# A change to a kernel

A Trainium2 kernel in Tile. Each change is traced through the code before it is run; then its result is given, and at the end why.

## The inputs

From the reference program:

~~~python
D_MODEL = 1024
BATCH = 1
SEQ = 256
DEPTH = 2
CHUNK = 128
EPS = 1e-6
A_GROUPS = 4
A_GROUP_DIM = 128
A_WIDTH = A_GROUPS * A_GROUP_DIM
B_HEADS = 4
B_KEY_DIM = 64
B_VAL_DIM = 128
B_QK_WIDTH = B_HEADS * B_KEY_DIM
B_V_WIDTH = B_HEADS * B_VAL_DIM
B_GATE_RANK = 16
B_GATE_NORMALIZER = 16.0
EVEN_SPLITS = (A_WIDTH, A_WIDTH, B_QK_WIDTH, B_QK_WIDTH, B_GATE_RANK, B_V_WIDTH, B_V_WIDTH)
EVEN_IN = sum(EVEN_SPLITS)
EVEN_MIX_WIDTH = A_WIDTH + B_V_WIDTH
C_HEADS = 16
C_HEAD_DIM = 64
C_WIDTH = C_HEADS * C_HEAD_DIM
ODD_SPLITS = (C_WIDTH, C_WIDTH, C_WIDTH, C_WIDTH, C_HEADS)
ODD_IN = sum(ODD_SPLITS)
D_FF_DENSE = 2816
N_EXPERTS = 8
TOP_K = 2
D_FF_EXPERT = 3584
N_EVEN = (DEPTH + 1) // 2
N_ODD = DEPTH // 2
kernel_name = "hybrid_gmlp_gla_fox_moe_trunk"
_drawn_inputs = setup_inputs
def setup_inputs(seed: int = 0) -> dict:
    key = jax.random.key(seed)
    ks = iter(jax.random.split(key, 32))
    f32 = jnp.float32
    def nrm(shape, scale):
        return jax.random.normal(next(ks), shape, f32) * scale
    def gain(shape):
        return 1.0 + 0.05 * jax.random.normal(next(ks), shape, f32)
    d = D_MODEL
    return {
        "x": jax.random.normal(next(ks), (BATCH, SEQ, d), f32),
        "even_norm_mix": gain((N_EVEN, d)),
        "even_w_in": nrm((N_EVEN, d, EVEN_IN), d ** -0.5),
        "even_gate_up": nrm((N_EVEN, B_GATE_RANK, B_QK_WIDTH), B_GATE_RANK ** -0.5),
        "even_gate_bias": nrm((N_EVEN, B_QK_WIDTH), 0.1),
        "even_w_s": nrm((N_EVEN, A_GROUPS, CHUNK, CHUNK), CHUNK ** -0.5),
        "even_b_s": 1.0 + 0.1 * jax.random.normal(next(ks), (N_EVEN, A_GROUPS, CHUNK), f32),
        "even_ln_g": gain((N_EVEN, A_WIDTH)),
        "even_ln_b": nrm((N_EVEN, A_WIDTH), 0.02),
        "even_head_g": gain((N_EVEN, B_HEADS, B_VAL_DIM)),
        "even_w_o": nrm((N_EVEN, EVEN_MIX_WIDTH, d), EVEN_MIX_WIDTH ** -0.5),
        "even_norm_ffn": gain((N_EVEN, d)),
        "even_ffn_w1": nrm((N_EVEN, d, D_FF_DENSE), d ** -0.5),
        "even_ffn_w3": nrm((N_EVEN, d, D_FF_DENSE), d ** -0.5),
        "even_ffn_w2": nrm((N_EVEN, D_FF_DENSE, d), D_FF_DENSE ** -0.5),
        "odd_norm_mix": gain((N_ODD, d)),
        "odd_w_in": nrm((N_ODD, d, ODD_IN), d ** -0.5),
        "odd_forget_bias": 2.0 + 0.5 * jax.random.normal(next(ks), (N_ODD, C_HEADS), f32),
        "odd_q_g": gain((N_ODD, C_HEAD_DIM)),
        "odd_k_g": gain((N_ODD, C_HEAD_DIM)),
        "odd_w_o": nrm((N_ODD, C_WIDTH, d), C_WIDTH ** -0.5),
        "odd_norm_ffn": gain((N_ODD, d)),
        "odd_router": nrm((N_ODD, d, N_EXPERTS), d ** -0.5),
        "odd_exp_w1": nrm((N_ODD, N_EXPERTS, d, D_FF_EXPERT), d ** -0.5),
        "odd_exp_w3": nrm((N_ODD, N_EXPERTS, d, D_FF_EXPERT), d ** -0.5),
        "odd_exp_w2": nrm((N_ODD, N_EXPERTS, D_FF_EXPERT, d), D_FF_EXPERT ** -0.5),
        "final_norm": gain((d,)),
    }
def setup_inputs(seed=0):
    import zlib
    import numpy as np
    out = dict(_drawn_inputs(seed))
    spreads = {}
    factors = {'even_ln_b': 3.491, 'odd_q_g': 4.599, 'odd_k_g': 4.676}
    for name, (base, spread) in spreads.items():
        noise = np.random.default_rng([zlib.crc32(name.encode()), seed]).standard_normal(out[name].shape)
        drawn = base * np.exp(spread * noise) if base else spread * noise
        out[name] = __import__('jax').numpy.asarray(drawn.astype(out[name].dtype))
    for name, factor in factors.items():
        out[name] = (out[name] * factor).astype(out[name].dtype)
    return out
~~~

## The kernel

This version passes the check below. Parts that the changes do not touch are left out, as marked.

~~~python
import numpy as np
from contextlib import ExitStack
import concourse.bass as bass
import concourse.tile as tile
from concourse import mybir
from concourse.bass import ds
F32 = mybir.dt.float32
F32R = mybir.dt.float32r
BF16 = mybir.dt.bfloat16
U32 = mybir.dt.uint32
I32 = mybir.dt.int32
AF = mybir.ActivationFunctionType
OP = mybir.AluOpType
AX = mybir.AxisListType
D = 1024
# ... lines 16 to 18 left out
ND = 4
LATE = (12, 3)
AT = 7
FL = 9
# ... lines 23 to 29 stand in the diff
    "even_w_in": ((1536, 128), (1024, 512), (512, 512), (1552, 512), (0, 512), (2064, 512)),
    "even_w_o": ((0, 512), (512, 512)),
    "even_ffn_w1": ((0, 256),) + tuple((c, 512) for c in range(256, 2816, 512)),
    "even_ffn_w3": ((0, 256),) + tuple((c, 512) for c in range(256, 2816, 512)),
# ... lines 34 to 53 left out
        tt = (r // m) * 2 * m + m + r % m
# ... lines 55 to 61 left out
def body(tc, A, out):
    nc = tc.nc
    V, S, T, G = nc.vector, nc.scalar, nc.tensor, nc.gpsimd
    ctx = ExitStack()
    with ctx:
        perm = ctx.enter_context(tc.tile_pool(name="perm", bufs=1))
        rawp = ctx.enter_context(tc.tile_pool(name="rawp", bufs=RAW_A))
        sp = ctx.enter_context(tc.tile_pool(name="sp", bufs=SPB))
        sm = ctx.enter_context(tc.tile_pool(name="sm", bufs=2))
# ... lines 71 to 74 left out
            return psum.tile([128, 512], F32, name="mm", tag=mm_tags[-1], bufs=1)
        def P_tr():
            return psum.tile([128, 512], F32, name="tr", tag="tr", bufs=2)
        def P_y():
            return psum.tile([128, 512], F32, name="y", tag="y", bufs=2)
        big = ctx.enter_context(tc.tile_pool(name="big", bufs=1))
# ... lines 81 to 90 left out
        small = perm.tile([128, 3], F32, name="small")
# ... lines 92 to 102 left out
        class Slot:
            def __init__(self, pool, tag):
                self.pool, self.tag = pool, tag
            def tile(self, shape, dtype, name, tag):
                return self.pool.tile(shape, dtype, name=name, tag=self.tag)
        raws = [rawp] * RAW_A
        count, once = [0], {}
# ... lines 110 to 114 left out
            r = src.tile([128, 2048], F32, name="raw", tag="raw")
# ... lines 116 to 141 left out
        def split(rs):
# ... lines 143 to 155 left out
        queue = {}
        def q(op, /, *a, **k):
            with ExitStack() as st:
                for i in queue.values():
                    st.enter_context(tc.issue_after(i))
                r = op(*a, **k)
            queue[r.ins.engine] = r.ins
            return r
# ... lines 164 to 188 left out
        def to_T(src, n, dst_h, dst_l, d0):
            pt = P_tr()
# ... lines 191 to 196 left out
        def rms(tt, g, after=None, h=None):
# ... lines 198 to 210 left out
        def first_norm(mx, src, wsrc):
# ... lines 212 to 217 left out
            raw = load(wsrc)[0]
# ... lines 219 to 222 left out
            gp, pt = [P_y(), P_y()], {}
# ... lines 224 to 232 left out
            def turn(tt, c):
                pt[tt, c] = P_tr() if len(pt) < 2 else P_mm()
                for j in range(4):
                    q(T.transpose, pt[tt, c][:, j * 128:(j + 1) * 128],
                      h[tt][:, (c * 4 + j) * 128:(c * 4 + j + 1) * 128], ident)
            def part(tt, c, i):
                d = [t[:, c * 4:c * 4 + 4, tt * 128:(tt + 1) * 128] for t in hT]
                pv = pt[tt, c].rearrange("p (j t) -> p j t", j=4)
                if i:
                    q(V.tensor_sub, d[1], pv, d[0].bitcast(F32))
                else:
                    q(S.activation, d[0], pv, AF.Copy)
# ... lines 245 to 280 left out
        def norm_T(g):
            hh = perm.tile([128, 8, 256], F32R, name="hTh", tag="hTh")
            hl = perm.tile([128, 8, 256], F32R, name="hTl", tag="hTl")
# ... lines 284 to 310 left out
        def proj_T_g(aT, rs, sink, nb=4):
# ... lines 312 to 324 left out
        def drain(g):
            for _ in g:
                pass
        def weave(mains, side):
            wait = 0
            for m in mains:
                for _ in m:
                    while side is not None and wait <= 0:
                        wait = next(side, None)
                        if wait is None:
                            side = None
                    wait = (wait or 0) - 1
            if side is not None:
                drain(side)
        def proj(*a, **k):
            drain(proj_g(*a, **k))
        def proj_T(*a, **k):
            drain(proj_T_g(*a, **k))
        def logsig(pool, dst, z, n, bias=0.0):
# ... lines 344 to 365 left out
        def gated(ps1, ps3, n, pool=None):
            nonlocal last_silu
            s1 = (pool or sm).tile([128, 512], F32, name="s1", tag="s1", bufs=2)[:, :n]
            last_silu = S.activation(s1, ps1, AF.Silu)
            V.tensor_mul(s1, ps3, s1)
            return s1
        def dense_ffn(aT, fp, norm):
            w1, w3, w2 = "even_ffn_w1", "even_ffn_w3", A["even_ffn_w2"][0]
            F = w2.shape[0]
            fs = [(0, F % 512)] * (F % 512 > 0) + [(f0, 512) for f0 in range(F % 512, F, 512)]
            def turn(s1, n):
                res = []
                for tt in range(2):
                    fh = fp.tile([128, 4, 128], F32R, name="fh", tag="fh", bufs=2)
                    fl = fp.tile([128, 4, 128], F32R, name="fl", tag="fl", bufs=2)
                    to_T(s1[tt], n // 128, fh, fl, 0)
                    res.append((fh, fl))
                return res
# ... lines 384 to 397 left out
            prev = None
            for i, (f0, n) in enumerate(fs):
                p1, p3 = {}, {}
# ... lines 401 to 407 left out
                if prev is not None:
                    fT = turn(prev[0], prev[2])
                drain(g1)
                if prev is not None:
                    down(prev[1], prev[2], fT)
                drain(g3)
                prev = ([gated(p1[tt], p3[tt], n, fp) for tt in range(2)], f0, n)
            return down(prev[1], prev[2], turn(prev[0], prev[2]), norm)
        def even_mixer(mx):
# ... lines 417 to 458 left out
            drain(qk)
# ... lines 460 to 468 left out
            st = mx.tile([128, 2, 256], F32, name="state")
# ... lines 470 to 472 left out
            def linear_attention():
# ... lines 474 to 511 left out
                pt = P_tr()
# ... lines 513 to 572 left out
            def sink_v(tt, ps):
                gv = sm.tile([128, 512], F32, name="gv", tag="s1", bufs=2)
# ... lines 575 to 627 left out
        def odd_mixer(hT, mx, slots, dram):
# ... lines 629 to 638 left out
            def sink_qk(dst, scale, c):
                def f(tt, ps):
# ... lines 641 to 649 left out
                    def turn():
                        pt = P_tr()
                        for j in range(4):
                            T.transpose(pt[:, j * 128:(j + 1) * 128], n[:, j * 128:(j + 1) * 128], ident)
                        pv = pt.rearrange("p (j t) -> p j t", j=4)
                        dv = dst[:, c * 4:(c + 1) * 4, tt * 128:(tt + 1) * 128]
                        if scale is None:
                            S.activation(dv, pv, AF.Copy)
                        else:
                            V.tensor_scalar(dv, pv, scale, None, op0=OP.mult)
# ... lines 660 to 667 left out
            pt = P_tr()
# ... lines 669 to 702 left out
            rs = mx.tile([128, 2, 16], F32, name="rs", tag="sel")
            oall = slots[4].tile([128, 2, D], F32, name="oall", tag="raw")
            lp = slots[6].tile([128, 4, 512], F32, name="lp", tag="raw")
            turns = [0, 0]
# ... lines 707 to 731 left out
            def turn_p(lg):
                pt = P_tr()
# ... lines 734 to 739 left out
            def values(tt, hs, pT, po):
                for j, h in enumerate(hs):
                    for sb in range(tt + 1):
                        T.matmul(po[:, (h % 8) * 64:(h % 8 + 1) * 64],
                                 pT[:, (j * (tt + 1) + sb) * 128:(j * (tt + 1) + sb + 1) * 128],
                                 v[:, sb, h * 64:(h + 1) * 64], start=sb == 0, stop=sb == tt)
# ... lines 746 to 784 left out
            last = proj_g(hT, wcols(win, 3584, 512), sink_og(1), tt_outer=True)
# ... lines 786 to 796 left out
        def moe(mp):
            ew1, ew3, ew2 = (A[f"odd_exp_w{i}"] for i in (1, 3, 2))
            FC = ew1.shape[1]
            def w_of(e, f):
                return tuple(w[e, f].rearrange("p (k n) -> p k n", k=k)
                             for w, k in ((ew1, 8), (ew3, 8), (ew2, 4)))
# ... lines 803 to 807 left out
            hn = [sm.tile([128, D], F32, name="hn", tag="h") for _ in range(2)]
# ... lines 809 to 816 left out
            pos = mp.tile([128, 2, 8], F32, name="pos")
            pp = [P_y(), P_y()]
            iota = cst[:, C_IOTA:C_IOTA + 128]
            iota_s = cst[:, C_STRICT:C_STRICT + 128]
            first = w_of(0, 0)
            l1, l3 = load(first[0]), load(first[1])
# ... lines 823 to 825 left out
            rs = mp.tile([128, 2], F32, name="rs2")
            pt, pl = {}, {}
# ... lines 828 to 854 left out
            def hi_w(i):
                wh = sp.tile([128, 1024], F32R, name="wh", tag="wh").rearrange("p (k n) -> p k n", k=2)
                wl = sp.tile([128, 1024], F32R, name="wl", tag="wl").rearrange("p (k n) -> p k n", k=2)
                q(S.activation, wh, l1[i // 2][:, (i % 2) * 2:(i % 2) * 2 + 2], AF.Copy)
                w1.append((wh, wl))
            def lo_w(i):
                for j in range(2):
                    q(V.tensor_sub, w1[i][1][:, j], l1[i // 2][:, (i % 2) * 2 + j], w1[i][0][:, j].bitcast(F32))
# ... lines 863 to 869 left out
            def top(tt):
                yield q(V.tensor_reduce, lg[:, tt], pl[tt].rearrange("p (a e) -> p e a", a=2),
                        axis=AX.X, op=OP.add)
                yield q(V.max, v8[:, tt], lg[:, tt])
                yield q(V.max_index, i8[:, tt], v8[:, tt], lg[:, tt])
                yield q(V.tensor_copy, f8[:, tt], i8[:, tt, 0:2])
                yield q(V.tensor_scalar, oh[:, tt], iota_e, f8[:, tt, 0:1], None, op0=OP.is_equal)
                yield q(V.scalar_tensor_tensor, maskb[:, tt], iota_e, f8[:, tt, 1:2], oh[:, tt],
                        op0=OP.is_equal, op1=OP.add)
            def place(tt):
                if tt:
                    q(T.matmul, pp[1][:, 0:8], cb[:, 128:256], maskb[:, 0], start=True, stop=False)
                q(T.matmul, pp[tt][:, 0:8], cb[:, 0:128], maskb[:, tt], start=tt == 0, stop=True)
            def select(tt):
                yield q(V.scalar_tensor_tensor, mask[:, tt], iota_e, f8[:, tt, 1:2], oh[:, tt],
# ... lines 885 to 899 stand in the diff
                for k in range(ND):
                    a, w = tsl(hT, k, tt), [v[:, k % 2] for v in w1[k // 2]]
                    q(T.matmul, pl["d", tt], a[i == 1], w[i == 2], start=i + k == 0,
# ... lines 903 to 919 stand in the diff
            square(1, 0); hi_w(1)
            turn_h(0, 0); turn_h(0, 1)
            hi_h(0, 0); square(1, 1); hi_h(0, 1)
            dense(0, 0)
            lo_h(0, 0); rstd(1); lo_h(0, 1)
            dense(0, 1)
# ... lines 926 to 928 left out
            lo_w(1)
            dense(0, 2)
            hi_h(1, 0); hi_h(1, 1); lo_h(1, 0); lo_h(1, 1)
            drain(top(0))
            route(1, 0); route(1, 1)
            fs = big.tile([128, 2, 512], F32, name="fs", tag="b0")
            hi_d(0)
            place(0); dense(1, 0); dense(1, 1)
# ... lines 937 to 951 stand in the diff
                q(V.reciprocal, w1, w1)
                q(V.tensor_mul, ex, ex, w1)
                q(V.tensor_sub, gt, mask, oh)
                q(V.tensor_mul, gt, gt, ex[:, :, None].to_broadcast([128, 2, 8]))
                for tt in range(2):
                    q(V.scalar_tensor_tensor, gt[:, tt], oh[:, tt], w1[:, tt:tt + 1], gt[:, tt],
                      op0=OP.mult, op1=OP.add)
                pc = P_tr()[:, 0:8]
                for tt in range(2):
                    q(T.matmul, pc, cb[:, 128:256], maskb[:, tt], start=tt == 0, stop=tt == 1)
                B = [128, 8, 8]
                cnt, key, rank = (mp.tile([128, 8], F32, name=n) for n in ("cnt", "key", "rank"))
                t3, own = (cst[:, C_ONES + c:C_ONES + c + 64].rearrange("p (a b) -> p a b", a=8)
# ... lines 965 to 971 stand in the diff
                q(V.tensor_tensor, own, rank[:, None, :].to_broadcast(B), iota_e[:, :, None].to_broadcast(B),
                  op=OP.is_equal)
                def pick(dst, src):
                    q(V.tensor_mul, t3, own, src[:, None, :].to_broadcast(B))
                    q(V.tensor_reduce, dst, t3, axis=AX.X, op=OP.add)
                order = mp.tile([128, 8], F32, name="order")
                pick(order, iota_e)
                q(V.tensor_copy, oint, order)
                gr = mp.tile([128, 2, 8], F32, name="gr")
                for tt in range(2):
                    pick(posr[:, tt], pos[:, tt])
                    pick(gr[:, tt], gt[:, tt])
                q(S.activation, gs[:, :, :, 0], gr, AF.Copy)
                q(V.tensor_sub, gs[:, :, :, 1], gr, gs[:, :, :, 0].bitcast(F32))
                q(V.tensor_scalar, cap, rank, float(NB), -64.0, op0=OP.is_ge, op1=OP.mult)
                q(V.tensor_scalar, cap, cap, 128.0, None, op0=OP.add)
                left = mp.tile([128, 8], F32, name="left")
# ... lines 989 to 995 stand in the diff
            posr = mp.tile([128, 2, 8], F32, name="posr")
# ... lines 997 to 1003 stand in the diff
                    lo = mp.tile([128, D], F32R, name="lo")
                else:
                    t = mp.tile([128, 2, D], F32R, name="hl", tag="hl")
                    hi, lo = t[:, 0], t[:, 1]
                q(S.activation, hi, hn[tt], AF.Copy)
                q(V.tensor_sub, lo, hn[tt], hi.bitcast(F32))
                hp.append((hi, lo))
            def side_of(par):
                return [b[:, :, par * 128:(par + 1) * 128] for b in xb]
            class Job:
                def __init__(self, w_of, posm, gate, small=False):
                    self.w_of, self.posm, self.gate, self.small = w_of, posm, gate, small
                    self.mate = None
            def gather(jobs, iotas, par):
                n = len(jobs)
                sel = mp.tile([128, 2, 256], F32R, name="sel", tag="sel")
                for i, job in enumerate(jobs):
                    job.sel = sel[:, :, i * 128:(i + 1) * 128]
                    for tt in range(2):
                        q(V.tensor_scalar, job.sel[:, tt], iotas[i], job.posm[:, tt], None, op0=OP.is_equal)
                yield
                xh, xl = jobs[0].cur = side_of(par)
                if n == 2:
                    jobs[1].cur = few_at(0, 512, "xs").rearrange("p (k t) -> p k t", k=8)
                w = 128 * n
                m = 512 // w
                for k0 in range(0, 8, m):
                    pg = P_tr()
                    for k in range(k0, k0 + m):
                        for t in range(4):
                            q(T.matmul, pg[:, (k - k0) * w:(k - k0 + 1) * w],
                              hp[t % 2][t // 2][:, k * 128:(k + 1) * 128], sel[:, t % 2, 0:w], start=t == 0, stop=t == 3)
                    yield
                    pv = pg.rearrange("p (j t) -> p j t", j=m)
                    ks = slice(k0, k0 + m)
                    q(S.activation, xh[:, ks], pv[:, :, 0:128], AF.Copy)
                    q(V.tensor_sub, xl[:, ks], pv[:, :, 0:128], xh[:, ks].bitcast(F32))
                    if n == 2:
# ... lines 1042 to 1048 stand in the diff
                for tt in range(2):
                    q(T.matmul, pb[:, 256:258], job.sel[:, tt], job.gate[:, tt], start=tt == 0, stop=tt == 1)
                yield
                if job.small:
                    job.sT = few_at(1536, 256, "sT")
# ... lines 1054 to 1065 stand in the diff
                    job.yb = big.tile([128, 2, 2, 512], F32R, name="yb", tag="b0")
                    for c, y in enumerate(job.y):
                        q(S.activation, job.yb[:, 0, c], y, AF.Copy, scale=job.gv)
                        q(V.scalar_tensor_tensor, job.yb[:, 1, c], y, job.gv, job.yb[:, 0, c].bitcast(F32),
                          op0=OP.mult, op1=OP.subtract)
                        yield
            def spread(job, ps, c, tt):
                ts = slice(tt * 128, (tt + 1) * 128)
                if job.small:
                    r = slice(c * 64, c * 64 + 64)
                    q(T.matmul, ps, job.sT[r, ts], job.yb[r], start=True, stop=True)
                    return
                for i in range(2):
                    q(T.matmul, ps, job.sT[:, ts], job.yb[:, i, c], start=i == 0, stop=i == 1)
            def add_to(job, cs, tt):
                pss = [P_tr() if c else P_mm() for c in cs] if job.small else [P_mm()]
                for c, ps in zip(cs, pss):
                    spread(job, ps, c, tt)
                yield
                for c, ps in zip(cs, pss):
                    q(V.tensor_add, x[:, tt, half(c)], x[:, tt, half(c)], ps)
            def scatter(job):
                return [add_to(job, cs, tt) for cs in (((0, 1),) if job.small else ((0,), (1,)))
                        for tt in range(2)]
# ... lines 1090 to 1101 stand in the diff
                    if (kind, st) not in raw:
                        job, f = steps[st]
                        raw[kind, st] = load(job.w_of(f)["ACB".index(kind)], (kind, st) == ("B", n - 1))
                    src = raw[kind, st][j // 2]
                    m = src.shape[1] // 2
                    return src[:, (j % 2) * m:(j % 2 + 1) * m]
                def is_small(t):
                    return steps[t[1]][0].small
                def ahead():
                    while state["split"] < len(seq):
                        kind, st, j = t = seq[state["split"]]
                        if is_small(t):
                            if state["split"] >= state["mm"] + SMALL_AHEAD:
                                break
                            quarter_of(kind, st, j)
                            state["split"] += 1
                            continue
                        ready = sum(not is_small(u) for u in seq[state["mm"]:state["split"]])
                        if ready >= (SPB if state["mm"] < len(seq) - LATE[0] else LATE[1]):
                            break
                        state["split"] += 1
                        src = quarter_of(kind, st, j)
                        m = src.shape[1]
                        wh = sp.tile([128, 1024], F32R, name="wh", tag="wh").rearrange("p (k n) -> p k n", k=m)
                        wl = sp.tile([128, 1024], F32R, name="wl", tag="wl").rearrange("p (k n) -> p k n", k=m)
                        q(S.activation, wh, src, AF.Copy)
                        q(V.tensor_sub, wl, src, wh.bitcast(F32))
                        wq[kind, st, j] = (wh, wl)
                def quarter(kind, st, j, ps, a, start, stop):
                    job = steps[st][0]
                    if job.small:
# ... lines 1133 to 1142 left out
                        state["mm"] += 1
                        return
                    wh, wl = wq.pop((kind, st, j))
                    if kind == "B":
                        prods = [(c, j, w[:, 0, half(c)], i) for w, i in ((wh, 0), (wl, 0), (wh, 1))
                                 for c in range(2)]
                        if stop:
                            prods.sort(key=lambda t: t[0])
                    else:
                        prods = ([(0, 2 * j + m, wh[:, m], i) for m in range(2) for i in range(2)] +
                                 [(0, 2 * j + m, wl[:, m], 0) for m in range(2)])
                    for t, (c, k, w, i) in enumerate(prods):
                        of = [p[0] for p in prods]
                        q(T.matmul, ps[c], a[i][:, k], w, start=start and c not in of[:t],
# ... lines 1157 to 1174 stand in the diff
                        work = later if state["open"] or not urgent else urgent
                        if next(work[0], "end") is None:
                            state["open"] = work is later
                            return
                        if work is later:
                            work.pop(0)
                            if state["open"]:
                                state["open"] = False
                                return
                        else:
                            work.pop(0)
                def downs(st, fT):
                    job, f = steps[st]
                    if f == 0:
                        job.y = [psum.tile([128, 512], F32, name="ys", tag="m3", bufs=1)] if job.small \
                            else [P_y(), P_y()]
                    for j in range(4):
                        quarter("B", st, j, job.y, fT, f == 0 and j == 0, f == FC - 1 and j == 3)
                        yield j
                        ahead()
# ... lines 1195 to 1201 stand in the diff
                        if first and i == 0 and j < ND // 2:
                            if j:
# ... lines 1204 to 1260 stand in the diff
                    close(job)
                else:
                    drain(evict(job))
                    for g in scatter(job):
                        drain(g)
            def turn(s1, small, dst=None):
                pf = P_tr()
                m = 2 if small else 4
                for j in range(m):
                    q(T.transpose, pf[:, j * 128:(j + 1) * 128], s1[:, j * 128:(j + 1) * 128], ident)
                if small:
                    t = few_at(1024, 256, "fTs").rearrange("p (k t) -> p k t", k=4)
                    q(S.activation, t.rearrange("p (h c) t -> p c h t", h=2),
                      pf[:, 0:256].rearrange("p (c h t) -> p c h t", c=2, h=2), AF.Copy)
                    return t
                if dst is None:
                    t = sm.tile([128, 2, 4, 128], F32R, name="fT", tag="gain", bufs=1)
                    dst = t[:, 0], t[:, 1]
                pv = pf.rearrange("p (j t) -> p j t", j=4)
                q(S.activation, dst[0], pv, AF.Copy)
                q(V.tensor_sub, dst[1], pv, dst[0].bitcast(F32))
                return dst
            def close(job):
# ... lines 1284 to 1286 left out
                drain(evict(job))
# ... lines 1288 to 1295 left out
                def put(tt, c):
                    q(V.scalar_tensor_tensor, hf[:, tt, half(c)], x[:, tt, half(c)], rs[:, tt:tt + 1],
# ... lines 1298 to 1301 left out
            def dyn(reg):
                def w_at(f):
                    return tuple(w[ds(reg, 1), f].rearrange("e p (k n) -> p (e k) n", k=k)
                                 for w, k in ((ew1, 8), (ew3, 8), (ew2, 4)))
                return w_at
            def ranked(r):
                at = []
                def w_at(f):
                    if not at:
# ... lines 1311 to 1342 stand in the diff
                        ge = mp.tile([128, 2, 2], F32R, name="ge")
                        gf = gt[:, :, ds(ei, 1)]
                        S.activation(ge[:, :, 0:1], gf, AF.Copy)
# ... lines 1346 to 1354 stand in the diff
            g = raw_tile(1, D)[:, 0]
            nc.sync.dma_start(g, bcast(A["final_norm"], D))
            hf = raw_tile(2, D)
            after = None
# ... lines 1359 to 1362 left out
        with tc.tile_pool(name="mx", bufs=1) as mx:
            phase(*[extra(mx, f"w{i}") for i in range(SP_EVEN)])
            out_even = even_mixer(mx)
        with tc.tile_pool(name="fp", bufs=1) as fp:
            phase(*[extra(fp, f"w{i}") for i in range(SP_FFN)])
            hT = out_even(norm_T(gains[0]))
            gains.append(gain(A["odd_norm_mix"]))
            hT = dense_ffn(hT, fp, norm_T(gains[1]))
        with tc.tile_pool(name="mp", bufs=1) as mp, tc.tile_pool(name="rawq", bufs=1) as rawq, \
                tc.tile_pool(name="dram", bufs=1, space=bass.MemoryType.DRAM) as dram:
            slots = [Slot(rawq, f"r{i}") for i in range(RAW_B)]
            phase(extra(rawq, "r8"))
            with tc.issue_after(last_silu.ins):
                pre = S.preload_act_table_set("natural_log_exp_and_others")
            with tc.issue_after(pre.ins):
                odd_mixer(hT, mp, slots, dram)()
# ... lines 1379 to 1385 stand in the diff
    from concourse.bass_utils import run_bass_kernel_spmd as _run
    nc = _bacc.Bacc("TRN2", target_bir_lowering=False, num_devices=1,
                     dynamic_dma_scratch_size=2048)
    arrays, aps = {}, {}
    for n, a in inputs.items():
        if n == "even_w_s":
            n, a = "w_s_T", np.transpose(a[0], (0, 2, 1))
        if n in CHUNKS:
            for c0, w in CHUNKS[n]:
                arrays[f"{n}_{c0}"] = np.ascontiguousarray(tiled(a[0][:, c0:c0 + w]))
            if n == "odd_w_in":
                arrays["odd_w_f"] = np.ascontiguousarray(tiled(a[0][:, 4096:4112]))
            continue
# ... lines 1399 to 1403 left out
    small = np.zeros((128, 3), np.float32)
    small[:, 0] = np.tile(inputs["odd_q_g"][0], 2)
    small[:, 1] = np.tile(inputs["odd_k_g"][0], 2)
# ... lines 1407 to 1419 left out
~~~

## The check

Each version is built for the chip and then run in the instruction-level simulator with its race detector on. The run must end, and the outputs must be finite and agree with the reference within bounds. A version can fail by a data race, a semaphore race, a deadlock, NaN or inf, wrong values, a read of memory that it has not written, or a refusal by the build. The simulator fills memory that was never written with NaN and refuses most reads of bytes that still belong to an earlier tile. Tile gives a tile its slot at its first write; tiles of one tag take their slots in the order in which the code first writes them, while other ready work may be reordered; a deadlock over slots is found when the kernel is built.

## Change 1, to the kernel above

~~~diff
--- before.py
+++ after.py
@@ -23,7 +23,7 @@
 RAW_ORDER = (7, 0, 2, 1, 3, 6, 4, 5, 8)
 LEVELS = (64, 32, 16, 8, 4, 2, 1)
 C_TRI, C_STRICT, C_ONES, C_IOTA, C_EI, C_N = 0, 128, 256, 384, 512, 520
-NB = 5
+NB = 4
 SMALL_AHEAD = 8
 E_U, E_LM, E_N = 0, 1152, 1152 + 448
 CHUNKS = {
@@ -885,15 +885,16 @@
                         op0=OP.is_equal, op1=OP.add)
                 yield q(V.scalar_tensor_tensor, pos[:, tt], pp[tt][:, 0:8], 1.0, mask[:, tt],
                         op0=OP.add, op1=OP.mult)
-                yield q(V.tensor_scalar, sel0[:, tt], iota, pos[:, tt, 0:1], None, op0=OP.is_equal)
-            def collect(c):
-                pt["x", c] = P_tr()
-                for j in range(4):
-                    k = c * 4 + j
+                yield q(V.tensor_scalar, sel0[:, tt], iota_s, pos[:, tt, 0:1], None, op0=OP.is_equal)
+            def collect():
+                px = P_tr()
+                for k in range(8):
                     for tt in range(2):
-                        q(T.matmul, pt["x", c][:, j * 128:(j + 1) * 128],
-                          hn[tt][:, k * 128:(k + 1) * 128], sel0[:, tt].bitcast(F32),
-                          start=tt == 0, stop=tt == 1)
+                        q(T.matmul, px[:, k * 64:(k + 1) * 64], hn[tt][:, k * 128:(k + 1) * 128],
+                          sel0[:, tt, 0:64].bitcast(F32), start=tt == 0, stop=tt == 1)
+                xs = few_at(0, 512, "xs").rearrange("p (k t) -> p k t", k=8)
+                q(S.activation, xs, px.rearrange("p (k t) -> p k t", k=8), AF.Copy)
+                return xs
             def dense(tt, i):
                 if i == 0:
                     pl["d", tt] = P_mm()
@@ -903,17 +904,18 @@
                       stop=i == 2 and k == ND - 1)
             def hi_d(tt):
                 q(S.activation, fs[:, tt], pl["d", tt], AF.Copy)
-            def hi_x(c):
-                q(S.activation, xb[0][:, c * 4:c * 4 + 4, 0:128],
-                  pt["x", c].rearrange("p (j t) -> p j t", j=4), AF.Copy)
-            def lo_x(c):
-                q(V.tensor_sub, xb[1][:, c * 4:c * 4 + 4, 0:128],
-                  pt["x", c].rearrange("p (j t) -> p j t", j=4),
-                  xb[0][:, c * 4:c * 4 + 4, 0:128].bitcast(F32))
             ex = mp.tile([128, 2], F32, name="ex")
             def odds():
                 q(V.tensor_sub, ex, v8[:, :, 1], v8[:, :, 0])
                 q(S.activation, ex, ex, AF.Exp)
+            q(V.tensor_copy, iota_s[:, 0:64], iota[:, 0:64])
+            q(V.tensor_scalar, iota_s[:, 64:128], iota[:, 64:128], -64.0, None, op0=OP.add)
+            few = big.tile([128, 2048], F32, name="few", tag="b1")
+            turns = {}
+            def few_at(base, n, name):
+                turns[name] = 1 - turns.get(name, 1)
+                at = base + turns[name] * n
+                return few[:, at:at + n]
             sel0 = mp.tile([128, 2, 128], F32R, name="sel", tag="sel")
             square(0, 0); square(0, 1); rstd(0); scale(0, 0); scale(0, 1)
             hi_w(0); lo_w(0)
@@ -937,15 +939,13 @@
             other = select(0)
             for _ in top(1):
                 next(other, None)
-            place(1); dense(1, 2); hi_w(2)
+            place(1); dense(1, 2)
             drain(select(1))
             odds()
             xb = (perm.tile([128, 8, 256], F32R, name="xbh", tag="hTh"),
                   perm.tile([128, 8, 256], F32R, name="xbl", tag="hTl"))
             hi_d(1)
-            collect(0); collect(1)
-            hi_w(3); lo_w(2); hi_x(0); lo_w(3); hi_x(1); lo_x(0); lo_x(1)
-            cur0 = (xb[0][:, :, 0:128], xb[1][:, :, 0:128])
+            cur0 = collect()
             def gates():
                 w1 = mp.tile([128, 2], F32, name="w1")
                 q(V.tensor_scalar, w1, ex, 1.0, None, op0=OP.add)
@@ -965,7 +965,7 @@
                            for c in (0, 64))
                 q(V.tensor_copy, cnt, pc)
                 q(V.scalar_tensor_tensor, key, cnt, 8.0, iota_e, op0=OP.mult, op1=OP.subtract)
-                q(V.tensor_scalar, key[:, 0:1], key[:, 0:1], 4096.0, None, op0=OP.add)
+                q(V.tensor_scalar, key[:, 0:1], key[:, 0:1], -4096.0, None, op0=OP.add)
                 q(V.tensor_tensor, t3, key[:, None, :].to_broadcast(B), key[:, :, None].to_broadcast(B),
                   op=OP.is_gt)
                 q(V.tensor_reduce, rank, t3, axis=AX.X, op=OP.add)
@@ -989,7 +989,9 @@
                 q(V.tensor_sub, left, cnt, cap)
                 cmax = mp.tile([128, 1], F32, name="cmax")
                 q(V.tensor_reduce, cmax, left, axis=AX.X, op=OP.max)
-                q(V.tensor_scalar, cmax, cmax, 128.0, None, op0=OP.add)
+                q(V.tensor_scalar, left, left, 256.0, None, op0=OP.add)
+                q(V.tensor_copy, lint, left)
+                q(V.tensor_scalar, cmax, cmax, 256.0, None, op0=OP.add)
                 q(V.tensor_copy, cint, cmax)
             gt = mp.tile([128, 2, 8], F32, name="gt")
             gs = mp.tile([128, 2, 8, 2], F32R, name="gs")
@@ -997,7 +999,8 @@
             cap = mp.tile([128, 8], F32, name="cap")
             oint = mp.tile([128, 8], I32, name="oint")
             cint = mp.tile([128, 1], I32, name="cint")
-            hp = []
+            lint = mp.tile([128, 8], I32, name="lint")
+            hp, ybs = [], []
             def part(tt):
                 if tt:
                     hi = sm.tile([128, D], F32R, name="hi", tag="h")
@@ -1042,7 +1045,6 @@
                         q(S.activation, jobs[1].cur[:, ks], pv[:, :, 128:192], AF.Copy)
                     yield
             def back(job):
-                t = "S" if job.small else "B"
                 pb = P_tr()
                 for tt in range(2):
                     q(T.transpose, pb[:, tt * 128:(tt + 1) * 128], job.sel[:, tt].bitcast(F32), ident)
@@ -1054,12 +1056,14 @@
                 else:
                     job.sT = mp.tile([128, 256], F32R, name="sT", tag="sT", bufs=2)
                 q(S.activation, job.sT, pb[:, 0:256], AF.Copy)
-                job.gv = mp.tile([128, 1], F32, name="gv1", tag="gv" + t, bufs=2)
+                job.gv = mp.tile([128, 1], F32, name="gv1", tag="gvs" if job.small else "gvb", bufs=2)
                 q(V.tensor_reduce, job.gv, pb[:, 256:258], axis=AX.X, op=OP.add)
                 yield
             def evict(job):
                 if job.small:
-                    job.yb = sm.tile([128, 512], F32, name="ybs", tag="h")
+                    if not ybs:
+                        ybs.append(sm.tile([128, 512], F32, name="ybs", tag="h"))
+                    job.yb = ybs[0]
                     q(S.activation, job.yb, job.y[0], AF.Copy, scale=job.gv)
                     yield
                 else:
@@ -1090,12 +1094,21 @@
             def experts(steps, iota, first=False):
                 n = len(steps)
                 bigs = list(dict.fromkeys(job for job, f in steps if not job.small))
-                seq = []
-                for i in range(n + 1):
-                    for kind in "ABC" if i < n - 1 else "ACB":
-                        st = i - (kind == "B")
-                        if 0 <= st < n:
-                            seq += [(kind, st, j) for j in range(4)]
+                plan, due = [], {}
+                for i, (job, f) in enumerate(steps):
+                    m = job.small
+                    if i == n - 1:
+                        plan += [("A", i), ("C", i)] + [("B", d) for d in sorted(due.values())] + [("B", i)]
+                    elif i and steps[i - 1][0].small == m:
+                        plan += [("A", i), ("B", due[m]), ("C", i)]
+                    else:
+                        plan += ([("B", due[m])] if m and m in due else []) + [("A", i), ("C", i)]
+                        if m and False in due:
+                            plan.append(("B", due.pop(False)))
+                    due[m] = i
+                done = set()
+                plan = [p for p in plan if not (p in done or done.add(p))]
+                seq = [(kind, st, j) for kind, st in plan for j in range(4)]
                 raw, wq = {}, {}
                 state = {"split": 0, "mm": 0, "open": False}
                 def quarter_of(kind, st, j):
@@ -1157,18 +1170,15 @@
                           stop=stop and c not in of[t + 1:])
                     state["mm"] += 1
                 if first:
-                    for j in range(4):
+                    for j in range(2):
                         wq["A", 0, j] = w1[j]
-                    raw["C", 0] = l3
-                    state["split"] = 4
-                    state["mm"] = ND // 2
-                    ahead()
-                    state["mm"] = 0
-                    bigs[0].cur, bigs[0].sel = cur0, sel0
+                    raw["A", 0], raw["C", 0] = l1, l3
+                    state["split"] = 8
+                    steps[0][0].cur, steps[0][0].sel = cur0, sel0
                 else:
                     drain(gather(bigs[:1], [iota], 0))
                     ahead()
-                prev, pick, fT = None, None, None
+                prev, pick, fTs, s1s = None, None, {}, {}
                 urgent, later = [], []
                 def side():
                     while urgent or later:
@@ -1195,7 +1205,15 @@
                     if f == FC - 1 and st < n - 1:
                         urgent.append(evict(job))
                         later.extend(scatter(job))
-                for i in range(n):
+                def later_turn(j):
+                    nonlocal prev
+                    if prev is not None and j == 1:
+                        st, prev = prev, None
+                        dst = None
+                        if ("B", st - 1) in plan[-2:] and not steps[st][0].small:
+                            dst = [b[:, 0:4] for b in side_of(len(bigs) % 2)]
+                        fTs[st] = turn(s1s.pop(st), steps[st][0].small, dst)
+                def up(i):
                     job, f = steps[i]
                     p1 = P_mm()
                     for j in range(4):
@@ -1204,57 +1222,86 @@
                                 ahead()
                                 continue
                             for tt in range(2):
-                                q(T.matmul, p1, sel0[:, tt].bitcast(F32), fs[:, tt], start=tt == 0,
-                                  stop=False)
+                                for h in range(2):
+                                    q(T.matmul, p1[h * 64:h * 64 + 64, 0:256],
+                                      sel0[:, tt, h * 64:h * 64 + 64].bitcast(F32),
+                                      fs[:, tt, h * 256:(h + 1) * 256], start=tt == 0, stop=False)
                             state["mm"] += ND // 2
                             continue
                         quarter("A", i, j, [p1], job.cur, j == 0, j == 3)
-                        if j == (1 if job.small else 2) and prev is not None:
-                            fT = turn(prev, steps[i - 1][0].small)
+                        later_turn(j)
                         ahead()
                     s1 = sm.tile([128, 512], F32, name="s1", tag="s1", bufs=2)
                     if job.small:
                         s1 = s1[:, 0:256]
                         p1 = p1[:, 0:256]
                     q(S.activation, s1, p1, AF.Silu)
-                    if 0 < i < n - 1:
-                        drain(downs(i - 1, fT))
+                    s1s[i] = s1
+                def early(i, j):
+                    nonlocal pick, rear
+                    if i == 0 and j == 0:
+                        part(0)
+                    if i == 0 and j == 2:
+                        part(1)
+                    if i == 1 and j < 2:
+                        if j == 0:
+                            rear = back(steps[0][0])
+                        next(rear)
+                    if i == 1 and j == 2:
+                        pick = gather([bigs[0], bigs[0].mate], [iota, iota_s], 0)
+                    if (i == 1 and j > 1) or i == 2:
+                        next(pick, None)
+                def gated(i):
+                    nonlocal prev
+                    job, f = steps[i]
                     p3 = P_mm()
                     for j in range(4):
                         quarter("C", i, j, [p3], job.cur, j == 0, j == 3)
                         if j == 3:
-                            q(V.tensor_mul, s1, p3[:, 0:256] if job.small else p3, s1)
+                            q(V.tensor_mul, s1s[i], p3[:, 0:256] if job.small else p3, s1s[i])
+                            later_turn(1)
+                            prev = i
+                        else:
+                            later_turn(j)
                         ahead()
-                        if first and (i, j) in ((2, 2), (4, 0)):
-                            part(i // 2 - 1)
-                        if j < 2:
-                            if first and i == 2 and j == 0:
-                                gates()
+                        if j < 2 or j == 2 and state["open"]:
                             side()
-                        if job.small:
-                            continue
-                        if j < 2 and f in (1, 3):
-                            if j == 0:
-                                rear = back(job) if f == 3 else back(job.mate) if job.mate else iter(())
-                            next(rear, None)
-                        b = bigs.index(job)
-                        if b + 1 < len(bigs):
-                            if f == FC - 3 and j == 0:
-                                nx = [v for v in (bigs[b + 1], bigs[b + 1].mate) if v]
-                                pick = gather(nx, [iota, iota_s], (b + 1) % 2)
-                                next(pick)
-                                when = ((4, 2), (5, 0), (5, 1), (5, 2), (5, 3), (6, 0), (6, 1), (6, 2))
-                                if len(nx) == 1:
-                                    when = when[1:3] + when[5:7]
-                            if f > 3 and (f, j) in when:
-                                next(pick)
-                    prev = s1
-                    if i == n - 1:
-                        last = iter(()) if n == 1 else downs(i - 1, fT)
-                        for j in last:
-                            if j == 1:
-                                fT = turn(s1, job.small, [b[:, 0:4] for b in side_of(len(bigs) % 2)])
-                drain(downs(n - 1, fT))
+                        if first and i < 3:
+                            early(i, j)
+                        if not job.small:
+                            onward(job, f, j)
+                def onward(job, f, j):
+                    nonlocal pick, rear, when
+                    if j < 2 and f in (1, 3):
+                        if j == 0:
+                            rear = back(job) if f == 3 else back(job.mate) if job.mate else iter(())
+                        next(rear, None)
+                    b = bigs.index(job)
+                    if b + 1 < len(bigs):
+                        if f == FC - 3 and j == 0:
+                            nx = [v for v in (bigs[b + 1], bigs[b + 1].mate) if v]
+                            pick = gather(nx, [iota, iota_s], (b + 1) % 2)
+                            next(pick)
+                            when = ((4, 2), (5, 0), (5, 1), (5, 2), (5, 3), (6, 0), (6, 1), (6, 2))
+                            if len(nx) == 1:
+                                when = when[1:3] + when[5:7]
+                        if f > 3 and (f, j) in when:
+                            next(pick)
+                rear = when = None
+                if first:
+                    gates()
+                for kind, st in plan:
+                    if kind == "A":
+                        up(st)
+                    elif kind == "C":
+                        gated(st)
+                    else:
+                        if st == n - 1:
+                            later_turn(1)
+                        fT = fTs.pop(st)
+                        for j in downs(st, fT):
+                            later_turn(j)
+                job = steps[-1][0]
                 while urgent or later:
                     side()
                 if first:
@@ -1311,32 +1358,25 @@
                         at.append(dyn(nc.sync.value_load(oint[0:1, r:r + 1], min_val=0, max_val=7)))
                     return at[0](f)
                 return w_at
-            q(V.tensor_copy, iota_s[:, 0:64], iota[:, 0:64])
-            q(V.tensor_scalar, iota_s[:, 64:128], iota[:, 64:128], -64.0, None, op0=OP.add)
-            few = big.tile([128, 2048], F32, name="few", tag="b1")
-            turns = {}
-            def few_at(base, n, name):
-                turns[name] = 1 - turns.get(name, 1)
-                at = base + turns[name] * n
-                return few[:, at:at + n]
-            jobs = [Job(ranked(r) if r else lambda f: w_of(0, f), posr[:, :, r:r + 1], gs[:, :, r], r >= NB)
+            jobs = [Job(ranked(r) if r < 7 else lambda f: w_of(0, f), posr[:, :, r:r + 1], gs[:, :, r], r >= NB)
                     for r in range(8)]
-            for r in range(NB, 8):
-                jobs[r - NB + 1].mate = jobs[r]
-            steps = [(jobs[0], f) for f in range(FC)]
-            lane = [[(jobs[r], f) for r in rs for f in range(FC)] for rs in (range(1, NB), range(NB, 8))]
+            for r in range(3):
+                jobs[r].mate = jobs[NB + r]
+            lane = [[(jobs[r], f) for r in rs for f in range(FC)] for rs in (range(NB), (7, 4, 5, 6))]
+            steps = lane[1][:3]
+            rest = lane[1][3:]
             for i, st in enumerate(lane[0]):
                 steps.append(st)
-                while lane[1] and ((len(lane[0]) - 1) * (22 - len(lane[1])) <= 20 * (i + 1)
-                                   or i == len(lane[0]) - 1):
-                    steps.append(lane[1].pop(0))
+                while len(rest) > 25 - 25 * (i + 1) // 28:
+                    steps.append(rest.pop(0))
             mm_tags[:] = [t for t in mm_tags if t != "m3"]
             experts(steps, iota, True)
-            over = nc.values_load(cint[0:1, 0:1], min_val=0, max_val=320)
-            with tc.If(over > 128):
+            over = nc.values_load(cint[0:1, 0:1], min_val=0, max_val=512)
+            with tc.If(over > 256):
                 V.tensor_sub(pos, pos, cap[:, None, :].to_broadcast([128, 2, 8]))
-                for again in range(2):
-                    with tc.For_i(0, 8, 1) as ei:
+                with tc.For_i(0, 8, 1) as ei:
+                    more = nc.values_load(lint[0:1, ds(ei, 1)], min_val=0, max_val=512)
+                    with tc.If(more > 256):
                         queue.clear()
                         pe = mp.tile([128, 2, 1], F32, name="pe")
                         V.tensor_scalar(pe, pos[:, :, ds(ei, 1)], 1.0, None, op0=OP.mult)
@@ -1346,9 +1386,6 @@
                         V.tensor_sub(ge[:, :, 1:2], gf, ge[:, :, 0:1].bitcast(F32))
                         one = Job(dyn(ei), pe, ge)
                         experts([(one, f) for f in range(FC)], iota)
-                    if not again:
-                        queue.clear()
-                        V.tensor_scalar(pos, pos, -128.0, None, op0=OP.add)
                 final()
         osrc = out.rearrange("o (a p) d -> p (o a) d", p=128)
         def final():
@@ -1379,7 +1416,7 @@
             raws[:] = [slots[i] for i in RAW_ORDER[:3]] + [rawp] * 3 + [slots[i] for i in RAW_ORDER[3:6]] + \
                 [rawp] * 2 + [slots[i] for i in RAW_ORDER[6:]]
             count[0] = 0
-            once[5] = Slot(mp, "hl")
+            once[0] = Slot(mp, "hl")
             moe(mp)
 def kernel(**inputs):
     import concourse.bacc as _bacc
~~~

### Trace

1. Hunks in order.
- `NB = 4`: four big ranks, four small ones.
- `select`/`collect`: `sel0` compares with `iota_s`; `collect` fills one 64-wide `xs` in `few`, PSUM tag `tr`.
- `hi_x`/`lo_x` removed; the `iota_s` rewrite, `few` (tag `b1`), `turns` and `few_at` moved up.
- Issue order: `hi_w(2)`, `hi_w(3)`, `lo_w(2)`, `lo_w(3)` and the writes of `xb` go; `cur0 = collect()`.
- `key` of expert 0: +4096 becomes -4096. `left`, `lint`, `cmax` shifted by 256.
- `hp, ybs`; the `gv` tags renamed; one shared `ybs` tile.
- `experts`: a `plan` of A, C, B entries; first-call state; `later_turn`, `up`, `early`, `gated`, `onward`.
- Jobs, mates, lanes, overflow loop; `once[0]` in place of `once[5]`.

2. Ranks. `t3` holds key[b] > key[a] and `rank` sums it, so a key lowered by 4096 puts expert 0 at rank 7. `ranked(r) if r < 7 else lambda f: w_of(0, f)` agrees, and `r >= NB` makes it small with `cap` = 128 - 64 = 64. `left` + 256 lies between 128 and 448 for counts 0 to 256, inside `max_val=512`. This closes.

3. Small selection. `iota_s[:, 64:128]` is iota - 64, so both halves of `sel0` select the same 64 positions. `collect` takes columns 0:64, 8 x 64 = 512 columns, one bank. The dense product in `up(0)` writes `p1[h * 64:h * 64 + 64, 0:256]`. Both h use `start=tt == 0` in one bank, but partitions 0-63 and 64-127 are different quadrants, and the Trainium skill's PSUM page makes the zero region bank by quadrant. This closes. Whether `cb` was copied from `cst` before the moved rewrite of `iota_s` stands in lines left out.

4. Steps. `lane[1]` is jobs 7, 4, 5, 6 times 7 slices (the constants 25 and 28 fit FC = 7). `steps` opens with (7,0), (7,1), (7,2); `rest` has 25. After big i the number popped is 25(i+1)//28: 0 for i = 0, 1 for i = 1, 25 for i = 27. So steps 3 and 4 are (0,0) and (0,1), step 5 is (7,3), and step 55, the last, is (6,6).

5. Plan by hand. i=0: A0, C0. i=1: A1, B0, C1. i=2: A2, B1, C2. i=3: A3, C3. i=4: A4, B3, C4. i=5: B2, A5, C5, B4. i=55: A55, C55, B53, B54, B55. Is each `fTs.pop(st)` preceded by a turn? C2 sets `prev = 2`, A3 at j = 1 turns it, B2 comes later. C5 sets 5 and B4 at j = 1 turns it. C55 sets 55 and B53 turns it. All are met, so this closes.

6. Who writes `xb` before the first big A? The tiles `xbh` and `xbl` (tags `hTh`, `hTl`) were filled in their first half by `hi_x` and `lo_x`; both are gone. In the new first call the branch `drain(gather(bigs[:1], [iota], 0))` is the `else` side and is not taken. The only writer left is `pick = gather([bigs[0], bigs[0].mate], [iota, iota_s], 0)` inside `early`.

7. How many resumptions does that generator need? With n = 2: w = 256, m = 512 // 256 = 2, so k0 = 0, 2, 4, 6. There is one `yield` after `sel`, then for each k0 one after the matmuls and one after the eviction: 1 + 4 x 2 = 9. The later use agrees: `next(pick)` at f = 4, j = 0 plus the eight entries of `when` make nine.

8. How many does `early` give? `gated` calls it under `if first and i < 3`, for j = 0..3. The line `if (i == 1 and j > 1) or i == 2: next(pick, None)` runs at (1,2), (1,3), (2,0), (2,1), (2,2), (2,3): six.
 - 1: `sel`, all columns.
 - 2: matmuls of k0 = 0.
 - 3: `xh[:, 0:2]`, `xl[:, 0:2]` and the mate's `cur[:, 0:2]`.
 - 4: matmuls of k0 = 2.
 - 5: eviction of 2:4.
 - 6: matmuls of k0 = 4, not evicted.
 Chunks 4 to 7 of `xb` stay unwritten after step 2.

9. Does anything resume `pick` before step 3 reads? `side()` works on `urgent` and `later`, which hold `evict` and `scatter` only. `onward` touches `pick` only from f = FC - 3 = 4, and there it replaces the generator before the first `next`. `early` ends at i = 2. So evictions 4:6 and 6:8 never happen for jobs 0 and 4.

10. The read. `plan` runs A3 next: `up(3)` with job 0 calls `quarter("A", i, j, [p1], job.cur, ...)`, where `cur` is `side_of(0)`. Its products read `a[i][:, k]` with k = `2 * j + m`. At j = 0 and 1, k = 0..3 are written. At j = 2, k = 4 and 5 are not written in `xbh` or `xbl`. The tile took its slot of tag `hTh` at its first write in resumption 3; those columns hold the bytes of the earlier hT tile of the same tag, or no data. Could another line write them? The `dst` of `later_turn` uses `[b[:, 0:4] ...]`, at the end only, and k below 4. Nothing closes the question: the simulator refuses this read.

11. Remaining places. The `xs` slots alternate: job 7 in 0, job 4 in 1, job 5 in 0, job 6 in 1. Job 4's slice 6 is item 10 of `rest`, popped when 25k//28 >= 11, k = 13, after big i = 12, that is (1,5). The gather for jobs 2 and 6 evicts into slot 1 from (5,0) of that same step, so by (5,2) it has overwritten chunks 0:4 that A of (4,6) still reads. That would give wrong values, but later. Job 4's own chunks 4:8 are never written either, and step 10 comes before both.

12. Overflow path. The one-job call has n = 7 and uses the draining branch, so its gather is complete. The plan is A0, C0, then A, B, C, with A6, C6, B5, B6 at the end; the turns match. `early` is not entered. This path closes.

13. Weighing. The certain and earliest fault is the first big up projection reading columns 4 to 7 of `xbh` and `xbl`, six resumptions against nine needed, on every schedule. The overwritten `xs` of job 4 comes later and would only show as wrong values. Forecast: a read of memory this tile never wrote, still holding an earlier tile's data.

Verdict before the run: it reads memory that it has not written, or goes out of bounds (chance of passing: 4 in 100).

### Result

The version read memory that it had not written, or went out of bounds.

~~~text
RuntimeError: Attempt to read data for sbuf tensor xbh_4029 (id: 568) accessed memory that's potentially conflicting with
  - hTh_3883 (line 823, 
~~~

## Trying a fix

Steps 8 to 10 found it: the refused read of xbh_4029, still conflicting with hTh_3883, follows six of nine gather resumptions. The rest belong at (2, 3). Step 11's loss of job 4's xs is mended too, by placing its slice 6 before big slice (1, 5).

~~~diff
--- before.py
+++ after.py
@@ -1252,4 +1252,6 @@
                     if (i == 1 and j > 1) or i == 2:
                         next(pick, None)
+                    if i == 2 and j == 3:
+                        drain(pick)
                 def gated(i):
                     nonlocal prev
@@ -1368,5 +1370,5 @@
             for i, st in enumerate(lane[0]):
                 steps.append(st)
-                while len(rest) > 25 - 25 * (i + 1) // 28:
+                while len(rest) > 25 - i + i // 12:
                     steps.append(rest.pop(0))
             mm_tags[:] = [t for t in mm_tags if t != "m3"]
~~~

The drain finishes resumptions 7 to 9, so all eight chunks of both cur views exist before A3. The new pace pops 0, 11, 24 and 25 small slices after big i = 0, 11, 26 and 27; job 4 finishes reading xs before job 6 writes it, and the last step stays (6, 6). PSUM tag tr keeps its two slots. The left-out parts of close and ahead, and the moved iota_s rewrite, remain the main risk. Chance of passing: 77 in 100.

The patched version passed the check.

The run confirms that the two hunks together pass; the patched version was not run on a chip. The drain cures the refused read: all nine resumptions are issued before A3. It gives up spreading the last three pieces over later quarters. The new pace keeps both lanes and moves job 4's slice 6 ahead of the overwrite. Neither hunk was run alone, so the pace hunk is supported by the recount only. The try speaks of left-out parts of `ahead`, but the body of `ahead` is printed in full; the lines left out nearby belong to the small-job branch of `quarter`.

## Why change 1 failed

The rule that decides the case comes from the check as stated: the simulator refuses most reads of bytes that no write of the tile's own covers and that still belong to an earlier tile, and it refused this one. In the passing kernel `hi_x` and `lo_x` protected these lines, by filling the first half of both tiles before the first expert.

A chip would be harmed (not run): half of the contraction for job 0 would use stale bytes, in all seven slices.

The trace in hindsight. Steps 7 to 10 decided it and hold. The result settles the doubt over whether anything else resumes `pick` or writes those columns.

Step 3 left open the order of `cb` against the rewrite of `iota_s`, whose lines are left out. The patched version keeps that order and passes, so the check finds no fault in it.

Step 12 closes the overflow path too soon. Expert 0 now always has `cap` 64, so a count of 256, which step 2 allows, leaves 192 positions, while the new loop runs one job of 128 positions per expert and no second round. Positions past 192 of expert 0 would be dropped. The patch leaves this as it is, and its pass does not show this path right for such counts.

Step 11's second fault holds in the failing code: `(4,6)` is the eleventh pop, after big `(1,5)`, while the gather overwrites its `xs` from `(5,0)`. The patched version lacks it: `25 - i + i // 12` makes eleven pops by i = 11, after `(1,4)`, before that eviction. As a failure of its own it is not run.

To carry over. When a block that filled a buffer gives way to a generator stepped by hand from a schedule, count its yields against every call that resumes it before the first read. Where two lanes share alternating slots, check too that the slower lane's last read comes before the next overwrite.
